# A change to a kernel

A Trainium2 kernel in raw Bass. Each change is traced through the code before it is run; then its result is given, and at the end why.

## The inputs

From the reference program:

~~~python
D_MODEL = 1024
BATCH = 1
SEQ = 256
DEPTH = 1
HEAD_DIM = 64
ROPE_THETA = 10000.0
NORM_EPS = 1e-6
NEG_INF = -1e30
NSA_HEADS = 8
NSA_KV_HEADS = 2
NSA_GROUP = NSA_HEADS // NSA_KV_HEADS
CMP_BLOCK = 32
CMP_STRIDE = 16
SLC_BLOCK = 64
SLC_TOPN = 16
WINDOW = 512
SLC_QBLOCK = 64
WIN_QBLOCK = 128
DSA_HEADS = 8
DSA_KV_RANK = 128
IDX_HEADS = 8
IDX_DIM = 64
DSA_TOPK = 256
DSA_QBLOCK = 128
PEER_HEADS = 8
PEER_KEYS = 128
PEER_EXPERTS = PEER_KEYS * PEER_KEYS
PEER_KEY_DIM = 128
PEER_HALF = PEER_KEY_DIM // 2
PEER_TOPK = 16
PEER_CHUNK = 128
NSA_Q_DIM = NSA_HEADS * HEAD_DIM
NSA_KV_DIM = NSA_KV_HEADS * HEAD_DIM
DSA_Q_DIM = DSA_HEADS * HEAD_DIM
IDX_Q_DIM = IDX_HEADS * IDX_DIM
IN_SPLITS = (NSA_Q_DIM, NSA_KV_DIM, NSA_KV_DIM, NSA_KV_DIM, NSA_KV_DIM, NSA_KV_DIM, NSA_KV_DIM,
             3 * NSA_HEADS, DSA_Q_DIM, DSA_KV_RANK, IDX_Q_DIM, IDX_DIM, IDX_HEADS, 2 * D_MODEL)
D_IN = sum(IN_SPLITS)
kernel_name = "hybrid_nsa_dsa_peer_adaln_block"
def setup_inputs(seed: int = 0) -> dict:
    key = jax.random.key(seed)
    ks = jax.random.split(key, 24)
    L, D = DEPTH, D_MODEL
    nrm = lambda k, shape, std: jax.random.normal(k, shape, jnp.float32) * std
    gain = lambda k, shape: 1.0 + 0.05 * jax.random.normal(k, shape, jnp.float32)
    return {
        "x": nrm(ks[0], (BATCH, SEQ, D), 1.0),
        "c": nrm(ks[1], (BATCH, D), 1.0),
        "ada_w": nrm(ks[2], (L, D, 6 * D), 0.5 * D ** -0.5),
        "ada_b": nrm(ks[3], (L, 6 * D), 0.01),
        "norm1_g": gain(ks[4], (L, D)),
        "w_in": nrm(ks[5], (L, D, D_IN), D ** -0.5),
        "cmp_pos": nrm(ks[6], (L, CMP_BLOCK, HEAD_DIM), 0.1),
        "cmp_w1_k": nrm(ks[7], (L, CMP_BLOCK, HEAD_DIM, HEAD_DIM), (CMP_BLOCK * HEAD_DIM) ** -0.5),
        "cmp_w2_k": nrm(ks[8], (L, HEAD_DIM, HEAD_DIM), HEAD_DIM ** -0.5),
        "cmp_w1_v": nrm(ks[9], (L, CMP_BLOCK, HEAD_DIM, HEAD_DIM), (CMP_BLOCK * HEAD_DIM) ** -0.5),
        "cmp_w2_v": nrm(ks[10], (L, HEAD_DIM, HEAD_DIM), HEAD_DIM ** -0.5),
        "kv_norm_g": gain(ks[11], (L, DSA_KV_RANK)),
        "w_uk": nrm(ks[12], (L, DSA_KV_RANK, HEAD_DIM), DSA_KV_RANK ** -0.5),
        "w_uv": nrm(ks[13], (L, DSA_KV_RANK, HEAD_DIM), DSA_KV_RANK ** -0.5),
        "w_br_nsa": nrm(ks[14], (L, NSA_Q_DIM, D), NSA_Q_DIM ** -0.5),
        "w_br_dsa": nrm(ks[15], (L, DSA_Q_DIM, D), DSA_Q_DIM ** -0.5),
        "w_out": nrm(ks[16], (L, D, D), D ** -0.5),
        "norm2_g": gain(ks[17], (L, D)),
        "peer_wq": nrm(ks[18], (L, D, PEER_HEADS * PEER_KEY_DIM), D ** -0.5),
        "peer_subkeys": nrm(ks[19], (L, PEER_HEADS, 2, PEER_KEYS, PEER_HALF), PEER_HALF ** -0.5),
        "peer_u": nrm(ks[20], (L, PEER_EXPERTS, D), D ** -0.5),
        "peer_v": nrm(ks[21], (L, PEER_EXPERTS, D), 0.5),
        "final_g": gain(ks[22], (D,)),
    }
def setup_inputs(seed=0):
    import zlib
    import numpy as np
    out = dict(_drawn_inputs(seed))
    spreads = {}
    factors = {'ada_b': 4.758,
     'norm1_g': 4.893,
     'cmp_pos': 7.117,
     'cmp_w1_k': 3.693,
     'cmp_w2_k': 3.697,
     'kv_norm_g': 8.0,
     'norm2_g': 3.009}
    for name, (base, spread) in spreads.items():
        noise = np.random.default_rng([zlib.crc32(name.encode()), seed]).standard_normal(out[name].shape)
        drawn = base * np.exp(spread * noise) if base else spread * noise
        out[name] = jnp.asarray(drawn.astype(out[name].dtype))
    for name, factor in factors.items():
        out[name] = (out[name] * factor).astype(out[name].dtype)
    return out
~~~

## The kernel

This version passes the check below. Parts that the changes do not touch are left out, as marked.

~~~python
from contextlib import ExitStack
import concourse.bass as bass
import numpy as np
from concourse import mybir
F32 = mybir.dt.float32
F32R = mybir.dt.float32r
I32 = mybir.dt.int32
U32 = mybir.dt.uint32
ALU = mybir.AluOpType
ACT = mybir.ActivationFunctionType
AX = mybir.AxisListType
P = 128
D = 1024
KT = D // P
T = 256
TT = T // P
DH = 64
HALF = DH // 2
HEADS = 8
# ... lines 20 to 22 left out
CMP_LEN, CMP_STEP = 32, 16
NCMP = T // CMP_STEP - 1
TOPK_DSA = min(256, T // 4)
KEYS = 128
TOPK = 16
SPLITS = (512, 128, 128, 128, 128, 128, 128, 24, 512, 128, 512, 64, 8, 2048)
NAMES = ("q_n", "kc", "vc", "ks", "vs", "kw", "vw", "g_n", "q_d", "ckv", "qi", "ki", "wi", "g_m")
CHUNKS = (("qi",), ("kc", "ks", "kw", "ki", "g_n", "wi"), ("ckv", "vc", "vs", "vw"), ("q_d",), ("q_n",))
START = dict(zip(NAMES, np.cumsum((0,) + SPLITS[:-1]).tolist()))
SIZE = dict(zip(NAMES, SPLITS))
CHUNK_COLS = [sum(SIZE[n] for n in c) for c in CHUNKS]
# ... lines 34 to 57 left out
WSLOTS = 6
# ... lines 59 to 62 left out
SLOT_OF = [POST_SLOT[c] if c in POST_SLOT else n % WSLOTS for n, c in enumerate(LOADS)]
USE_OF = [SLOT_OF[:n].count(SLOT_OF[n]) for n in range(len(LOADS))]
# ... lines 65 to 82 stand in the diff
        jobs.append(("ckv", tt))
    for tt in range(TT):
        jobs.append(("kdvd", tt))
    for r in (4, 5, 6, 7, 8, 9):
# ... lines 87 to 92 stand in the diff
EACH = len(UNITS) // TT
UNIT_GATE = [4 + u if u < EACH else None for u in range(len(UNITS))]
# ... lines 95 to 108 left out
ON_DVE = [v for v in range(FIRST_STEPS) if v % SHARE == SHARE // 2]
# ... lines 110 to 116 stand in the diff
LAST = (STEPS - 2, STEPS - 1)
EARLY_STEPS = 2
FIRST_HALF = STEPS // TT
def build(nc, A, out):
    with ExitStack() as ctx:
        def sb(name, cols, parts=P, dt=F32):
            return ctx.enter_context(nc.sbuf_tensor(name, [parts, cols], dt))
        def sem(name):
            return ctx.enter_context(nc.semaphore(name))
        arena = sb("arena", KEYS * T)
# ... lines 127 to 148 left out
        ident = table("ident")
        x3 = xT[:, :].rearrange("p (k t) -> p k t", k=KT)
        def tiles(t, k):
            return t.rearrange("p (k t) -> p k t", k=k)
        wslot = [t[:, s * WCOLS:(s + 1) * WCOLS] for t in (arena, extra) for s in range(WSLOTS // 2)]
        at = WSLOTS // 2 * WCOLS
# ... lines 155 to 161 stand in the diff
        g2diag = arena[:, at:at + D]
        h2row = [extra[:, 11 * D:12 * D], arena[:, at + 3 * D:at + 4 * D]]
        x1row = [arena[:, at + (4 + tt) * D:at + (5 + tt) * D] for tt in range(TT)]
        sq1 = tiles(arena[:, at + 8 * T:at + 16 * T], KT)
        ada_sum = [arena[:, at + 16 * T + i * 512:at + 16 * T + (i + 1) * 512] for i in range(4)]
# ... lines 167 to 174 stand in the diff
        at += 16 * T
        ckvT = arena[:, at:at + T]
        kdv = arena[:, at + T:at + 2 * T].rearrange("p (a n) -> p a n", a=TT)
        at += 2 * T
        scr = arena[:, at:]
        zv = scr[:, 0:1024].rearrange("p (a n) -> p a n", a=TT)
        zk = scr[:, 1024:1088].rearrange("p (a n) -> p a n", a=TT)
        rope_a = scr[:, 1088:1600]
        rope_b = scr[:, 1600:2112]
# ... lines 184 to 201 stand in the diff
        pcT = [rope_b[:, 256 + i * 128:256 + (i + 1) * 128] for i in range(2)]
        otmp = rq[0]
# ... lines 204 to 217 left out
        at = 96 + 2 * NCAND
# ... lines 219 to 245 left out
        ssb = [ring[:, i * 512:(i + 1) * 512] for i in range(2)]
        pT = [ring[:, 1024 + i * 512:1024 + (i + 1) * 512] for i in range(2)]
        o_nsa = [ring[:, 3072 + i * 512:3072 + (i + 1) * 512] for i in range(2)]
        o_dsa = [rope_a, rope_b]
        BB = [ctx.enter_context(nc.psum_tensor(f"banks{i}", [P, 1024], F32)) for i in range(4)]
        B = [BB[i // 2][:, (i % 2) * 512:(i % 2 + 1) * 512] for i in range(8)]
# ... lines 252 to 260 stand in the diff
        w_in = [sem(f"w_in{s}") for s in range(WSLOTS)]
# ... lines 262 to 269 left out
        roped, job_done, job_out = sem("roped"), sem("job_done"), sem("job_out")
        ck_sum, ck_root, ck_ready = sem("ck_sum"), sem("ck_root"), sem("ck_ready")
        gexp = sem("gexp")
        logit_done, relu_done, relu_used = sem("logit_done"), sem("relu_done"), sem("relu_used")
        blk_ready, hid_done, hid_in, tanh_done = sem("blk_ready"), sem("hid_done"), sem("hid_in"), sem("tanh_done")
# ... lines 275 to 281 stand in the diff
        fill_done, fill_out = sem("fill_done"), sem("fill_out")
        o_ready, ot_done, ot_ready = sem("o_ready"), sem("ot_done"), sem("ot_ready")
# ... lines 284 to 292 left out
        g2_ready = sem("g2_ready")
# ... lines 294 to 311 left out
        def _(sp):
            sp.dma_start(par[:, :], A["par"]).then_inc(par_in, 16)
            sp.dma_start(x3, A["x"].rearrange("(k p) t -> p k t", p=P)).then_inc(x_in, 16)
            for n, (kind, m) in enumerate(LOADS):
# ... lines 316 to 319 left out
                if kind == "win":
                    at = KT * CHUNK_AT[m]
                    dst, src = slot[:, 0:KT * CHUNK_COLS[m]], A["w_in"][:, at:at + KT * CHUNK_COLS[m]]
                else:
                    dst, src = slot, A["w_" + kind][m]
                if kind == "ada" and m < 4:
                    half = WCOLS // 2
                    sp.dma_start(dst[:, 0:half], src[:, 0:half]).then_inc(ada_in[m], 16)
                    dst, src = dst[:, half:], src[:, half:]
# ... lines 329 to 341 left out
            for n in range(TT + 1):
                sp.wait_ge(y_ready, n + 1)
                tt, half = (0, slice(0, D)) if n == 0 else (1, slice((n - 1) * 512, n * 512))
# ... lines 345 to 347 left out
        def _(pe):
# ... lines 349 to 389 left out
            def job(n):
                kind, *what = JOBS[n]
                bank = B[4 + n % 3]
# ... lines 393 to 403 stand in the diff
                    nc.tensor.transpose(bank[:, 0:P], zv[:, tt, 0:P], ident)
                    for g in range(2):
                        last = nc.tensor.transpose(bank[0:DH, (1 + g) * P:(2 + g) * P],
                                                   zv[:, tt, P + g * DH:P + (g + 1) * DH], ident)
                else:
                    tt, = what
                    pe.wait_ge(job_out, n - 1)
                    last = nc.tensor.matmul(bank[:, 0:2 * DH], ckvT[:, tt * P:(tt + 1) * P], wukv, start=True, stop=True)
                last.then_inc(job_done, 1)
            def gate(m):
                w = chunk(pe, "gate", m // 4).rearrange("p (k n) -> p k n", k=KT)
                if m:
                    pe.wait_ge(fill_out, m)
# ... lines 417 to 433 left out
                project_part(1, tt, 4)
# ... lines 435 to 452 stand in the diff
            pe.wait_ge(w1_in, 32)
            pe.wait_ge(blk_ready, 1)
            for v, w1 in enumerate((w1k, w1v)):
                for l in range(CMP_LEN // 2):
# ... lines 457 to 479 stand in the diff
                nc.tensor.transpose(pct_bank[tt][0:HEADS * NCMP, 0:P], pc[:, tt, :], ident).then_inc(pct_done, 1)
            def block_output(tt):
                pe.wait_ge(pct_ready, tt + 1)
                pe.wait_ge(vbd_ready, tt + 1)
                nc.tensor.matmul(B[4][:, :], pcT[tt][0:HEADS * NCMP, :], vbd[0:HEADS * NCMP, :],
                                 start=True, stop=True).then_inc(oc_done, 1)
            pe.wait_ge(job_out, len(JOBS))
            pe.wait_ge(z_read, 10 - 2)
# ... lines 488 to 495 stand in the diff
            block_scores(0)
            gate(2)
# ... lines 498 to 515 stand in the diff
                pe.wait_ge(p_ready, u + 1)
# ... lines 517 to 523 left out
            def unit_output(u):
                b, tt, hp = UNITS[u]
                g = u // 4
                pe.wait_ge(pt_ready, u + 1)
                if hp == 0:
                    if g in (0, 4):
                        pe.wait_ge(oc_read, tt + 1)
# ... lines 531 to 537 stand in the diff
                        else:
                            first = (2 + b) * P + (h // 4) * DH
# ... lines 540 to 542 left out
                                                v, start=(s == 0), stop=(s == tt))
# ... lines 544 to 553 stand in the diff
                    return piece(pe, kind, m).rearrange("p (k n) -> p k n", k=KT)
                return chunk(pe, kind, m // 4).rearrange("p (k n) -> p k n", k=KT)[:, :, (m % 4) * P:(m % 4 + 1) * P]
            def branch(tt, m):
# ... lines 557 to 560 left out
                pe.wait_ge(ot_ready, 2 * (tt + 1))
# ... lines 562 to 602 left out
            def rows(dst, src, tt):
# ... lines 604 to 606 left out
            def value_step(v):
# ... lines 608 to 612 left out
                for half in range(2):
# ... lines 614 to 616 left out
                    if v == STEPS - 1 and half == 0:
                        last.then_inc(first_half_done, 1)
# ... lines 619 to 625 stand in the diff
                    gate(UNIT_GATE[u])
                if 0 <= u - 1 < EACH:
# ... lines 628 to 638 stand in the diff
                mix_out(0, m)
# ... lines 640 to 645 left out
            for m in range(1, KT + 1):
# ... lines 647 to 652 left out
                if m == 3:
                    rows(BB[3], h2, 0).then_inc(h2row_done, 1)
# ... lines 655 to 663 stand in the diff
                    unit_output(UNIT_AT[g - 2 * BEHIND - 2])
# ... lines 665 to 705 left out
        def _(pool):
# ... lines 707 to 738 left out
        def _(act):
            steps = [0]
            def link(ins):
                steps[0] += 1
                ins.then_inc(act_step, 1)
                act.wait_ge(act_step, steps[0])
# ... lines 745 to 764 left out
            nc.scalar.activation(rstd[:, :], B[0][:, 0:T], ACT.Sqrt, bias=eps[:, 0:1], scale=1.0 / D).then_inc(root_ready, 1)
# ... lines 766 to 776 left out
            def job_copy(n):
                kind, *what = JOBS[n]
# ... lines 779 to 816 stand in the diff
                act.wait_ge(fill_done, m + 1)
                for tt in range(TT):
                    last = nc.scalar.activation(gates[tt][:, m, :], B[6 if m else 3][:, tt * P:(tt + 1) * P], ACT.Copy)
                last.then_inc(fill_out, 1)
            act.wait_ge(hid_done, 1)
            gate_copy(0)
            def logit_copy(q):
                ns = (q // 4 + 1) * P
# ... lines 825 to 831 stand in the diff
            def block_copy(tt):
                act.wait_ge(pct_done, tt + 1)
                nc.scalar.activation(pcT[tt][0:HEADS * NCMP, :], pct_bank[tt][0:HEADS * NCMP, 0:P], ACT.Copy).then_inc(pct_ready, 1)
# ... lines 835 to 841 left out
            def unit_exp(u):
                ns = (UNITS[u][1] + 1) * P
                act.wait_ge(s_masked, u + 1)
# ... lines 845 to 849 left out
            def unit_pt(u):
# ... lines 851 to 854 left out
                nc.scalar.activation(pT[u % 2][:, 0:n], B[2 + u % 2][:, 0:n], ACT.Copy).then_inc(pt_ready, 1)
# ... lines 856 to 862 stand in the diff
# ... lines 863 to 866 left out
            def root2(tt):
                act.wait_ge(ssq2_ready, tt + 1)
                nc.scalar.activation(rstd[:, tt * P:(tt + 1) * P], B[2][:, 0:P], ACT.Sqrt, bias=eps[:, 0:1],
                                     scale=1.0 / D).then_inc(root2_ready, 1)
# ... lines 871 to 882 left out
            def h2row_copy(tt):
                act.wait_ge(h2row_done, tt + 1)
                nc.scalar.activation(h2row[tt], (BB[3], BB[0])[tt][:, :], ACT.Copy).then_inc(h2row_out, 1)
# ... lines 886 to 889 left out
            for u in range(EACH + 1):
# ... lines 891 to 894 left out
                if u < EACH:
# ... lines 896 to 906 stand in the diff
# ... lines 907 to 910 left out
            def diagonal(v):
# ... lines 912 to 915 left out
                if v in DVE_NO:
                    nc.scalar.activation(amount[:, v:v + 1], gel[:, v:v + 1], ACT.Copy, scale=weight[:, v:v + 1]).then_inc(amount_ready, 1)
# ... lines 918 to 945 left out
            for g in range(STEPS):
# ... lines 947 to 978 left out
                if g == AT_G2ROW - 1:
                    act.wait_ge(g2_ready, 1)
                    for k in range(KT):
                        nc.scalar.activation(g2diag[:, k * P:(k + 1) * P], ident, ACT.Identity,
                                             scale=mod[:, 5 * KT + k:5 * KT + k + 1]).then_inc(g2diag_ready, 1)
# ... lines 984 to 986 left out
                if g == AT_G2ROW + 3:
                    for k in range(KT):
                        nc.scalar.activation(g2diag[:, k * P:(k + 1) * P], ident, ACT.Identity,
                                             scale=param("gf")[:, k:k + 1]).then_inc(gfdiag_ready, 1)
# ... lines 991 to 1003 left out
        def _(dve):
            steps = [0]
            V = nc.vector
            def link(ins):
                steps[0] += 1
                ins.then_inc(dve_step, 1)
                dve.wait_ge(dve_step, steps[0])
# ... lines 1011 to 1073 left out
            def rope(r):
                c, tt = ROPES[r]
# ... lines 1076 to 1082 stand in the diff
                    dve.wait_ge(z_done, 2 * pos + tt + 1)
                    src = B[(2 * pos + tt) % 4][:, 0:cols]
# ... lines 1085 to 1090 left out
                if r:
                    dve.wait_ge(roped, r)
# ... lines 1093 to 1097 left out
                else:
                    last.then_inc(z_read, 1)
                    read[0] += 1
# ... lines 1101 to 1107 stand in the diff
                rope(r)
# ... lines 1109 to 1113 left out
            for tt in range(TT):
                dve.wait_ge(zv_ready, tt + 1)
                dve.wait_ge(*((ck_sum, tt) if tt else (roped, 4)))
                V.tensor_tensor_reduce(out=rope_a[:, 0:P], in0=zv[:, tt, 0:P], in1=zv[:, tt, 0:P], scale=1.0, scalar=0.0,
                                       op0=ALU.mult, op1=ALU.add, accum_out=small[:, tt:tt + 1]).then_inc(ck_sum, 1)
# ... lines 1119 to 1121 left out
                V.tensor_scalar(zv[:, tt, 0:P], zv[:, tt, 0:P], small[:, 4 + tt:5 + tt], None, ALU.mult).then_inc(ck_ready, 1)
# ... lines 1123 to 1135 stand in the diff
                        last = V.tensor_tensor(dst, src, pos.unsqueeze(1).unsqueeze(1).to_broadcast([DH, 2, NCMP, lh]), ALU.add)
# ... lines 1137 to 1145 left out
            V.tensor_tensor(hid[:, 120:180], hid[:, 60:120], x, ALU.mult).then_inc(hid_in, 1)
# ... lines 1147 to 1149 left out
            V.tensor_copy(hidrep.rearrange("p (g r n) -> p g r n", g=2, r=4),
                          hid[:, 330:360].rearrange("p (g n) -> p g n", g=2).unsqueeze(2).to_broadcast([DH, 2, 4, NCMP])).then_inc(hid_ready, 1)
# ... lines 1152 to 1156 left out
            def score_add(q):
                tt, hp = divmod(q, 4)
# ... lines 1159 to 1165 stand in the diff
                        dve.wait_ge(relu_done, q + 1)
# ... lines 1167 to 1170 left out
                    else:
                        V.scalar_tensor_tensor(sc, r, wh, sc, ALU.mult, ALU.add).then_inc(relu_used, 1)
# ... lines 1173 to 1175 left out
            rows = HEADS * NCMP
            def block_values():
                V.tensor_tensor(vbd[0:rows, :].rearrange("p (h f) -> p h f", h=HEADS),
                                vcmp[0:rows, :].unsqueeze(1).to_broadcast([rows, HEADS, DH]),
                                table("bmask")[0:rows, :].unsqueeze(2).to_broadcast([rows, HEADS, DH]), ALU.mult).then_inc(vbd_ready, 1)
            def block_max(tt):
# ... lines 1182 to 1188 stand in the diff
                dve.wait_ge(cexp_done, tt + 1)
# ... lines 1190 to 1195 left out
                V.tensor_tensor(s, s, csum[:, 0:8].unsqueeze(2).to_broadcast([P, HEADS, NCMP]), ALU.mult).then_inc(pc_ready, 1)
# ... lines 1197 to 1201 left out
                dve.wait_ge(oc_read, tt + 1)
# ... lines 1203 to 1209 stand in the diff
            block_norm(0)
            block_sum(0)
            def finish(g):
# ... lines 1213 to 1219 stand in the diff
                    V.tensor_tensor(o_dsa[tt].rearrange("p (h f) -> p h f", h=HEADS), o,
                                    r.unsqueeze(2).to_broadcast([P, HEADS, DH]), ALU.mult).then_inc(o_read, 1)
                    dve.wait_ge(o_read, g + 1)
                else:
                    link(V.tensor_tensor(r, r, gate3[:, tt, :, BRANCHES[b][3]], ALU.mult))
                    V.tensor_tensor(otmp.rearrange("p (h f) -> p h f", h=HEADS), o,
                                    r.unsqueeze(2).to_broadcast([P, HEADS, DH]), ALU.mult).then_inc(o_read, 1)
                    dve.wait_ge(o_read, g + 1)
                    link(V.tensor_tensor(o_nsa[tt], o_nsa[tt], otmp, ALU.add))
            def unit_mask(u):
                b, tt, hp = UNITS[u]
                ns = (tt + 1) * P
                dve.wait_ge(s_done, u + 1)
                if u >= 2:
                    dve.wait_ge(pt_done, u - 1)
                if u == 0:
# ... lines 1236 to 1242 stand in the diff
                V.tensor_scalar(negmax[:, 2 * (u % 2):2 * (u % 2) + 2], rowmax[:, 2 * (u % 2):2 * (u % 2) + 2], -1.0, None,
                                ALU.mult).then_inc(s_masked, 1)
# ... lines 1245 to 1252 left out
            def heads_done(tt):
                dve.wait_ge(o_read, 3 * (tt + 1))
                V.tensor_copy(small[:, 8:9], small[:, 4:5]).then_inc(o_ready, 1)
# ... lines 1256 to 1264 left out
            def residual(tt, m):
                dve.wait_ge(mo_done, KT * tt + m + 1)
                x = x3[:, m, tt * P:(tt + 1) * P]
                V.scalar_tensor_tensor(x, B[m % 2][:, 0:P], mod[:, 2 * KT + m:2 * KT + m + 1], x, ALU.mult, ALU.add).then_inc(x1_ready, 1)
# ... lines 1269 to 1275 left out
            for u in range(EACH):
# ... lines 1277 to 1279 left out
                for m, k in UNIT_ADA[u]:
# ... lines 1281 to 1293 stand in the diff
            for i in range(4):
# ... lines 1295 to 1525 left out
def first_pieces():
    cols = np.arange(6 * D)
    cols[0:2 * D] = cols[0:2 * D].reshape(2, 4, 2 * P).transpose(1, 0, 2).reshape(-1)
    return cols
def late_pieces(ada_w, w_br, w_out, peer_wq):
    def tiles(w, rows, cols):
        return w[rows, cols].reshape(-1, P, cols.stop - cols.start).transpose(1, 0, 2).reshape(P, D)
# ... lines 1533 to 1537 left out
    return np.stack([source[kind](m, j) for kind, m, j in LATE])
def kernel(**inputs):
# ... lines 1540 to 1544 left out
    def tiles(w):
        return w.reshape(-1, P, w.shape[1]).transpose(1, 0, 2).reshape(P, -1)
# ... lines 1547 to 1552 stand in the diff
        "par": par,
# ... lines 1554 to 1566 stand in the diff
        "subkeys": a["peer_subkeys"][0].transpose(1, 3, 0, 2).reshape(P, HEADS * KEYS),
        "uv": np.concatenate([a["peer_u"][0], a["peer_v"][0]], 1),
# ... lines 1569 to 1580 left out
~~~

## The check

Each version is built for the chip and then run in the instruction-level simulator with its race detector on. The run must end, and the outputs must be finite and agree with the reference within bounds. A version can fail by a data race, a semaphore race, a deadlock, NaN or inf, wrong values, a read of memory that it has not written, or a refusal by the build. The simulator fills memory that was never written with NaN and refuses most reads of bytes that still belong to an earlier tile.

## Change 1, to the kernel above

~~~diff
--- before.py
+++ after.py
@@ -65,18 +65,23 @@
 BEFORE = [max((i for i in range(n) if SLOT_OF[i] == SLOT_OF[n]), default=None) for n in range(len(LOADS))]
 CHUNK_NO = {c: n for n, c in enumerate(LOADS)}
 WCOLS = KT * 512
-QI, QD, QN = 0, 8, 16
-KC, KS, KW, KI, VC, KD = 0, 2, 4, 6, 7, 9
+PAIRS = HEADS // 2
+QI, QD, QN = 0, PAIRS, 2 * PAIRS
+KS, KW, KI, KD = 0, 1, 2, 3
+KC, VC = 0, 2
 ROPES = [(0, 0), (0, 1), (1, 0), (1, 1), (3, 0), (3, 1), ("kd", 0), ("kd", 1), (4, 0), (4, 1)]
 ROPE_HEADS = {0: 8, 1: 7, 3: 8, 4: 8, "kd": 1}
 def transpose_jobs():
     jobs = []
     def heads(r):
         c, tt = ROPES[r]
-        dst, first = {0: ("q", QI), 3: ("q", QD), 4: ("q", QN), 1: ("k", KC), "kd": ("k", KD)}[c]
-        n = ROPE_HEADS[c]
-        for h in range(0, n, 4):
-            jobs.append(("rope", r, h, min(4, n - h), dst, first + h, tt))
+        if c == 1:
+            jobs.append(("rope", r, "c", 0, 2, tt))
+            jobs.append(("rope", r, "k", KS, 3, tt))
+        elif c == "kd":
+            jobs.append(("rope", r, "k", KD, 1, tt))
+        else:
+            jobs.append(("rope", r, "q", {0: QI, 3: QD, 4: QN}[c], PAIRS, tt))
     for r in (0, 1, 2, 3):
         heads(r)
     for tt in range(TT):
@@ -87,6 +92,9 @@
         heads(r)
     return jobs
 JOBS = transpose_jobs()
+CKV_JOB = min(j for j, w in enumerate(JOBS) if w[0] == "ckv")
+KDVD_JOB = min(j for j, w in enumerate(JOBS) if w[0] == "kdvd")
+QN_JOB = min(j for j, w in enumerate(JOBS) if w[0] == "rope" and w[1] == 8)
 BRANCHES = (("slc", QN, KS, 1), ("win", QN, KW, 2), ("dsa", QD, KD, None))
 UNITS = [(b, tt, hp) for tt in range(TT) for b in range(3) for hp in range(HEADS // 2)]
 GROUPS = len(UNITS) // 4
@@ -110,7 +118,7 @@
 ON_PE = [v for v in range(STEPS) if v not in ON_DVE and v != STEPS - 2]
 PE_NO = {v: i for i, v in enumerate(ON_PE)}
 DVE_NO = {v: i for i, v in enumerate(ON_DVE)}
-UNIT_AT = {7 + 3 * i: EACH + i for i in range(EACH)}
+UNIT_AT = {8 + 3 * i: EACH + i for i in range(EACH)}
 AT_OT, AT_BR, AT_OUT, AT_SSQ, AT_WQ, AT_H2ROW = 52, 56, 74, 93, 99, 118
 AT_BLK, AT_X1ROW, AT_G2ROW, AT_OUT0 = 7, 122, 133, 148
 BEHIND = 3
@@ -155,7 +163,7 @@
         hT = tiles(arena[:, at:at + KT * T], KT)
         at += KT * T
         q_at = at
-        q_tile = [tiles(arena[0:DH, at + tt * 24 * P:at + (tt + 1) * 24 * P], 24) for tt in range(TT)]
+        q_tile = [tiles(arena[:, at + tt * 3 * D:at + tt * 3 * D + 3 * PAIRS * P], 3 * PAIRS) for tt in range(TT)]
         oT = tiles(arena[:, at:at + D], KT).rearrange("p (b k) t -> p b k t", b=2)
         q2T = tiles(arena[:, at + D:at + 2 * D], KT)
         sq2 = tiles(arena[:, at + 2 * D:at + 3 * D], KT)
@@ -167,8 +175,9 @@
         at += 24 * T
         g2row = arena[:, at:at + D]
         gfrow = arena[:, at + D:at + 2 * D]
-        kT = tiles(arena[0:DH, at:at + 10 * T], 10)
-        at += 10 * T
+        kT = tiles(arena[:, at:at + 4 * T], 4)
+        kvc = tiles(arena[0:DH, at + 4 * T:at + 8 * T], 4)
+        at += 8 * T
         blk = arena[:, at:at + CMP_LEN * 2 * NCMP].rearrange("p (v l n) -> p v l n", v=2, l=CMP_LEN // 2)
         gates = [tiles(arena[:, at + tt * 16 * P:at + (tt + 1) * 16 * P], 16) for tt in range(TT)]
         sub = [arena[:, at + tt * 2048:at + (tt + 1) * 2048].rearrange("p (s n) -> p s n", n=KEYS) for tt in range(TT)]
@@ -184,18 +193,18 @@
         rq = [scr[:, 2112 + i * 512:2112 + (i + 1) * 512] for i in range(2)]
         hid = scr[0:DH, 3136:3496]
         hidrep = scr[0:DH, 3496:3616]
-        kcmpT = scr[0:DH, 5084:5114]
+        kcmpT = scr[:, 5084:5114]
         csum = best8
         score = scr[:, 3660:4172].rearrange("p (a n) -> p a n", a=TT)
         work = scr[:, 4172:4684].rearrange("p (a n) -> p a n", a=TT)
         wukv = scr[:, 4684:4812]
         vcmp = wukv[:, 0:DH]
-        w2kv = scr[0:DH, 4812:4940]
+        w2kv = scr[0:DH, 5114:5306]
         posT = scr[0:DH, 4940:4972]
         ssig = scr[:, 4972:4972 + TT * 24]
         wis = scr[:, 5020:5020 + TT * HEADS]
         rowsum = scr[:, 5036:5036 + GROUPS * HEADS]
-        assert at + 5114 <= KEYS * T
+        assert at + 5306 <= KEYS * T
         relu = [rope_a, rope_b]
         vbd = rope_a
         pc = rope_b[:, 0:240].rearrange("p (a n) -> p a n", a=TT)
@@ -252,9 +261,10 @@
         acc = [BB[3], BB[2]]
         score_bank = [[BB[1], BB[2]], [BB[1], BB[2]]]
         merge_bank = [[B[4], B[5]], [B[2], B[3]]]
+        turn_bank = [[B[6], B[7]], [B[0], B[1]]]
         o_bank = [B[4], B[5], B[4], B[5], B[4], B[5]]
-        logit_bank = [B[0], B[1], B[2], B[3], B[2], B[3], B[2], B[3]]
-        cs_bank, pct_bank = [B[0], B[4]], [B[2], B[4]]
+        logit_bank = [BB[q % 2] for q in range(4)] + [BB[1 - q % 2] for q in range(4)]
+        cs_bank, pct_bank = [BB[0], BB[2]], [B[2], B[4]]
         logit_relu = [relu[0], relu[1], relu[0], relu[1], ssb[0], ssb[1], ssb[0], ssb[1]]
         par_in, x_in, tab_in, sk_in = sem("par_in"), sem("x_in"), sem("tab_in"), sem("sk_in")
         w1_in, w2_in, out_done = sem("w1_in"), sem("w2_in"), sem("out_done")
@@ -275,7 +285,7 @@
         hid_ready, cmpkv_done, cmpkv_ready = sem("hid_ready"), sem("cmpkv_done"), sem("cmpkv_ready")
         cs_done, cs_in, cexp_done, pc_ready = sem("cs_done"), sem("cs_in"), sem("cexp_done"), sem("pc_ready")
         pct_done, pct_ready, oc_done, oc_read = sem("pct_done"), sem("pct_ready"), sem("oc_done"), sem("oc_read")
-        vbd_ready = sem("vbd_ready")
+        vbd_ready, s_lower = sem("vbd_ready"), sem("s_lower")
         ada_in = [sem(f"ada_in{m}") for m in range(4)]
         s_done, s_masked, p_ready, pt_done = sem("s_done"), sem("s_masked"), sem("p_ready"), sem("pt_done")
         pt_ready, o_unit, o_read = sem("pt_ready"), sem("o_unit"), sem("o_read")
@@ -393,11 +403,14 @@
                 if n >= 3:
                     pe.wait_ge(job_out, n - 2)
                 if kind == "rope":
-                    r, h, count, _, _, _ = what
+                    r, to, first, count, _ = what
                     pe.wait_ge(roped, r + 1)
                     for i in range(count):
-                        last = nc.tensor.transpose(bank[0:DH, i * P:(i + 1) * P],
-                                                   rq[r % 2][:, (h + i) * DH:(h + i + 1) * DH], ident)
+                        if to == "c":
+                            last = nc.tensor.transpose(bank[0:DH, i * P:(i + 1) * P], rq[r % 2][:, i * DH:(i + 1) * DH], ident)
+                        else:
+                            pair = i + (1 if JOBS[n - 1][2:3] == ("c",) else 0)
+                            last = nc.tensor.transpose(bank[:, i * P:(i + 1) * P], rq[r % 2][:, pair * P:(pair + 1) * P], ident)
                 elif kind == "ckv":
                     tt, = what
                     pe.wait_ge(ck_ready, tt + 1)
@@ -435,18 +448,17 @@
             for c in range(2):
                 for tt in range(TT):
                     project_part(c, tt, 6)
-            for n in range(0, 4):
+            for n in range(0, 2):
                 job(n)
             project(2, 2)
-            for n in range(4, 8):
+            for n in range(2, CKV_JOB):
                 job(n)
             project(3, 3)
-            job(8)
-            job(9)
+            for n in range(CKV_JOB, KDVD_JOB):
+                job(n)
             project(4, 4)
             pe.wait_ge(w2_in, 48)
-            first_qn = min(j for j, w in enumerate(JOBS) if w[0] == "rope" and w[1] == 8)
-            for n in range(10, first_qn):
+            for n in range(KDVD_JOB, QN_JOB):
                 job(n)
             pe.wait_ge(z_read, 6)
             gate(0)
@@ -457,23 +469,26 @@
                     last = nc.tensor.matmul(B[7][0:DH, 320 + 64 * v:320 + 64 * v + 2 * NCMP], w1[:, l, :], blk[:, v, l, :],
                                             start=(l == 0), stop=(l == CMP_LEN // 2 - 1))
             last.then_inc(hid_done, 1)
-            for n in range(first_qn, len(JOBS)):
+            for n in range(QN_JOB, len(JOBS)):
                 job(n)
             def logits(q):
                 tt, hp = divmod(q, 4)
                 ns = (tt + 1) * P
-                if q == 3:
+                if q == 1:
                     pe.wait_ge(fill_out, 1)
-                if q >= 6:
+                if q in (2, 3, 6, 7):
                     pe.wait_ge(relu_done, q - 1)
                 for i in range(2):
-                    last = nc.tensor.matmul(logit_bank[q][:, i * ns:(i + 1) * ns], q_tile[tt][:, QI + 2 * hp + i, :],
-                                            kT[:, KI, 0:ns], start=True, stop=True)
+                    rows = slice(i * DH, (i + 1) * DH)
+                    last = nc.tensor.matmul(logit_bank[q][:, i * 512:i * 512 + ns], q_tile[tt][rows, QI + hp, :],
+                                            kT[rows, KI, 0:ns], start=True, stop=True)
                 last.then_inc(logit_done, 1)
             def block_scores(tt):
-                for h in range(HEADS):
-                    last = nc.tensor.matmul(cs_bank[tt][:, h * NCMP:(h + 1) * NCMP], q_tile[tt][:, QN + h, :],
-                                            kcmpT[:, (h // 4) * NCMP:(h // 4 + 1) * NCMP], start=True, stop=True)
+                for hp in range(PAIRS):
+                    for i in range(2):
+                        rows = slice(i * DH, (i + 1) * DH)
+                        last = nc.tensor.matmul(cs_bank[tt][:, i * 512 + hp * NCMP:i * 512 + (hp + 1) * NCMP], q_tile[tt][rows, QN + hp, :],
+                                                kcmpT[rows, i * NCMP:(i + 1) * NCMP], start=True, stop=True)
                 last.then_inc(cs_done, 1)
             def block_turn(tt):
                 pe.wait_ge(pc_ready, tt + 1)
@@ -488,8 +503,8 @@
             for q in range(4):
                 logits(q)
             pe.wait_ge(hid_ready, 1)
-            nc.tensor.matmul(B[7][0:DH, P:P + 2 * NCMP], w2kv[:, 0:DH], hid[:, 300:330], start=True, stop=True)
-            nc.tensor.matmul(B[7][0:HEADS * NCMP, T:T + DH], hidrep, w2kv[:, DH:2 * DH], start=True, stop=True).then_inc(cmpkv_done, 1)
+            nc.tensor.matmul(B[7][:, P:P + 2 * NCMP], w2kv[:, 0:2 * DH], hid[:, 300:330], start=True, stop=True)
+            nc.tensor.matmul(B[7][0:HEADS * NCMP, T:T + DH], hidrep, w2kv[:, 2 * DH:3 * DH], start=True, stop=True).then_inc(cmpkv_done, 1)
             gate(1)
             pe.wait_ge(cmpkv_ready, 1)
             pe.wait_ge(relu_done, 4)
@@ -498,18 +513,23 @@
             block_turn(0)
             gate(3)
             block_output(0)
-            def unit_scores(u):
+            def unit_scores(u, i):
                 b, tt, hp = UNITS[u]
                 ns = (tt + 1) * P
                 _, q0, k0, _ = BRANCHES[b]
-                if u >= 2:
+                if i == 0 and tt == 0 and u >= 1:
+                    pe.wait_ge(s_masked, u)
+                if i == 0 and tt == 1:
                     pe.wait_ge(s_masked, u - 1)
-                for i in range(2):
-                    h = 2 * hp + i
-                    kh = k0 if b == 2 else k0 + h // 4
-                    last = nc.tensor.matmul(B[u % 2][:, i * ns:(i + 1) * ns], q_tile[tt][:, q0 + h, :],
-                                            kT[:, kh, 0:ns], start=True, stop=True)
-                last.then_inc(s_done, 1)
+                if i == 1 and tt == 1:
+                    pe.wait_ge(s_lower, u - EACH + 1)
+                rows = slice(i * DH, (i + 1) * DH)
+                dst = B[i][:, 0:ns] if tt == 0 else B[u % 2][:, i * ns:(i + 1) * ns]
+                last = nc.tensor.matmul(dst, q_tile[tt][rows, q0 + hp, :], kT[rows, k0, 0:ns], start=True, stop=True)
+                if i == 1:
+                    last.then_inc(s_done, 1)
+                elif tt == 1:
+                    last.then_inc(s_lower, 1)
             def unit_transposes(u):
                 _, tt, _ = UNITS[u]
                 ns = (tt + 1) * P
@@ -531,7 +551,7 @@
                     if g >= 2:
                         pe.wait_ge(o_read, g - 1)
                 for i in range(2):
-                    h = 2 * hp + i
+                    h = PAIRS * i + hp
                     for s in range(tt + 1):
                         if b == 2:
                             v = kdv[:, s, DH:2 * DH]
@@ -544,10 +564,13 @@
                 last.then_inc(o_unit, 1)
             def turn_outputs(tt):
                 pe.wait_ge(o_ready, tt + 1)
+                if tt == 0:
+                    pe.wait_ge(g2_ready, 1)
+                    pe.wait_ge(fill_out, 16)
                 for b in range(2):
                     src = (o_nsa, o_dsa)[b][tt]
                     for k in range(4):
-                        last = nc.tensor.transpose(B[b][:, k * P:(k + 1) * P], src[:, k * P:(k + 1) * P], ident)
+                        last = nc.tensor.transpose(turn_bank[tt][b][:, k * P:(k + 1) * P], src[:, k * P:(k + 1) * P], ident)
                     last.then_inc(ot_done, 1)
             def columns(kind, tt, m):
                 if tt:
@@ -619,7 +642,8 @@
                 last.then_inc(v_used, 1)
             for u in range(EACH + 2):
                 if u < EACH:
-                    unit_scores(u)
+                    unit_scores(u, 0)
+                    unit_scores(u, 1)
                 if u in ADA_AT:
                     ada(ADA_AT[u])
                 if u < EACH:
@@ -628,11 +652,9 @@
                     unit_transposes(u - 1)
                 if u >= 2:
                     unit_output(u - 2)
-            logits(4)
-            logits(5)
+            for q in range(4, 8):
+                logits(q)
             turn_outputs(0)
-            logits(6)
-            logits(7)
             for m in range(KT):
                 branch(0, m)
             for m in range(KT):
@@ -655,9 +677,12 @@
             pe.wait_ge(sub_ready, HEADS)
             for g in range(STEPS + 1):
                 if g in UNIT_AT:
-                    unit_scores(UNIT_AT[g])
+                    assert g - 1 in PE_NO
+                    unit_scores(UNIT_AT[g], 0)
                 if g - 1 in PE_NO and g - 1 >= EARLY_STEPS:
                     value_step(g - 1)
+                if g in UNIT_AT:
+                    unit_scores(UNIT_AT[g], 1)
                 if g - BEHIND - 2 in UNIT_AT:
                     unit_transposes(UNIT_AT[g - BEHIND - 2])
                 if g - 2 * BEHIND - 2 in UNIT_AT:
@@ -779,38 +804,38 @@
                 bank = B[4 + n % 3]
                 act.wait_ge(job_done, n + 1)
                 if kind == "rope":
-                    r, _, count, to, head, tt = what
-                    dst = q_tile[tt][:, head:head + count, :] if to == "q" else kT[:, head:head + count, tt * P:(tt + 1) * P]
-                    last = nc.scalar.activation(dst, bank[0:DH, 0:count * P].rearrange("p (h t) -> p h t", h=count), ACT.Copy)
+                    r, to, first, count, tt = what
+                    dst = (q_tile[tt][:, first:first + count, :] if to == "q" else
+                           (kT if to == "k" else kvc)[:, first:first + count, tt * P:(tt + 1) * P])
+                    src = bank[0:DH, 0:count * P] if to == "c" else bank[:, 0:count * P]
+                    last = nc.scalar.activation(dst, src.rearrange("p (h t) -> p h t", h=count), ACT.Copy)
                 elif kind == "ckv":
                     tt, = what
-                    nc.scalar.activation(kT[:, VC:VC + 2, tt * P:(tt + 1) * P],
+                    nc.scalar.activation(kvc[:, VC:VC + 2, tt * P:(tt + 1) * P],
                                          bank[0:DH, P:3 * P].rearrange("p (h t) -> p h t", h=2), ACT.Copy)
                     last = nc.scalar.activation(ckvT[:, tt * P:(tt + 1) * P], bank[:, 0:P], ACT.Identity, scale=param("kvg"))
                 else:
                     tt, = what
                     last = nc.scalar.activation(kdv[:, tt, :], bank[:, 0:2 * DH], ACT.Copy)
                 last.then_inc(job_out, 1)
-            for n in range(0, 4):
+            for n in range(0, 2):
                 job_copy(n)
             for tt in range(TT):
                 act.wait_ge(z_done, 4 + tt + 1)
                 nc.scalar.activation(zv[:, tt, :], B[tt][:, :], ACT.Copy).then_inc(zv_ready, 1)
-            for n in range(4, 8):
+            for n in range(2, CKV_JOB):
                 job_copy(n)
             for tt in range(TT):
                 act.wait_ge(ck_sum, tt + 1)
                 nc.scalar.activation(small[:, 2 + tt:3 + tt], small[:, tt:tt + 1], ACT.Sqrt,
                                      bias=eps[:, 0:1], scale=1.0 / P).then_inc(ck_root, 1)
-            for n in range(8, len(JOBS) - 4):
+            for n in range(CKV_JOB, QN_JOB):
                 job_copy(n)
             nc.scalar.activation(small[:, 9:10], eps[:, 0:1], ACT.Tanh)
-            for n in range(len(JOBS) - 4, len(JOBS) - 2):
-                job_copy(n)
+            job_copy(QN_JOB)
             act.wait_ge(hid_in, 1)
             nc.scalar.activation(hid[:, 120:180], hid[:, 120:180], ACT.Tanh, scale=float(np.sqrt(2.0 / np.pi))).then_inc(tanh_done, 1)
-            for n in range(len(JOBS) - 2, len(JOBS)):
-                job_copy(n)
+            job_copy(QN_JOB + 1)
             act.wait_ge(zk_ready, 2)
             nc.scalar.activation(ssig.rearrange("p (a n) -> p a n", a=TT), zk[:, :, 0:24], ACT.Exp, scale=-1.0).then_inc(gexp, 1)
             def gate_copy(m):
@@ -825,7 +850,9 @@
                 act.wait_ge(logit_done, q + 1)
                 if q >= 2:
                     act.wait_ge(relu_used, q - 1)
-                nc.scalar.activation(logit_relu[q][:, 0:2 * ns], logit_bank[q][:, 0:2 * ns], ACT.Relu, scale=DH ** -0.5).then_inc(relu_done, 1)
+                nc.scalar.activation(logit_relu[q][:, 0:2 * ns].rearrange("p (i n) -> p i n", i=2),
+                                     logit_bank[q][:, :].rearrange("p (i n) -> p i n", i=2)[:, :, 0:ns],
+                                     ACT.Relu, scale=DH ** -0.5).then_inc(relu_done, 1)
             def block_exp(tt):
                 act.wait_ge(cs_in, tt + 1)
                 nc.scalar.activation(pc[:, tt, :], pc[:, tt, :], ACT.Exp, scale=DH ** -0.5).then_inc(cexp_done, 1)
@@ -856,7 +883,7 @@
             def turn_copies(tt):
                 for b in range(2):
                     act.wait_ge(ot_done, 2 * tt + b + 1)
-                    nc.scalar.activation(oT[:, b, :, :], B[b][:, :].rearrange("p (k t) -> p k t", k=4), ACT.Copy).then_inc(ot_ready, 1)
+                    nc.scalar.activation(oT[:, b, :, :], turn_bank[tt][b][:, :].rearrange("p (k t) -> p k t", k=4), ACT.Copy).then_inc(ot_ready, 1)
             def open_gates(tt):
                 for i in range(KT // 2):
                     g = gates[tt].rearrange("p (b m) t -> p b m t", b=2)[:, :, 2 * i:2 * i + 2, :]
@@ -896,11 +923,9 @@
                     gate_copy(UNIT_GATE[u])
             act.wait_ge(fill_out, 16)
             open_gates(0)
-            logit_copy(4)
-            logit_copy(5)
+            for q in range(4, 8):
+                logit_copy(q)
             turn_copies(0)
-            logit_copy(6)
-            logit_copy(7)
             open_gates(1)
             nc.scalar.activation(small[:, 9:10], eps[:, 0:1], ACT.Sqrt)
             for k in range(KT):
@@ -1076,7 +1101,7 @@
                 n = ROPE_HEADS[c]
                 cols = n * DH
                 if c == "kd":
-                    dve.wait_ge(job_out, 10 + tt + 1)
+                    dve.wait_ge(job_out, KDVD_JOB + tt + 1)
                     src = kdv[:, tt, 0:DH]
                 else:
                     pos = c
@@ -1101,7 +1126,10 @@
                     dve.wait_ge(z_read, read[0])
                 if r >= 2:
                     dve.wait_ge(job_done, 1 + max(j for j, w in enumerate(JOBS) if w[0] == "rope" and w[1] == r - 2))
-                V.tensor_tensor(rq[r % 2][:, 0:cols], rope_a[:, 0:cols], rope_b[:, 0:cols], ALU.add).then_inc(roped, 1)
+                last = V.tensor_tensor(rq[r % 2][:, 0:cols], rope_a[:, 0:cols], rope_b[:, 0:cols], ALU.add)
+                if c in (1, "kd"):
+                    last = V.tensor_tensor(rq[r % 2][:, cols:cols + DH], rope_a[:, cols - DH:cols], rope_b[:, cols - DH:cols], ALU.add)
+                last.then_inc(roped, 1)
             read = [0]
             dve.wait_ge(tab_in, 16)
             for r in range(2):
@@ -1123,13 +1151,13 @@
             dve.wait_ge(ck_ready, 2)
             for r in range(4, 8):
                 rope(r)
-            dve.wait_ge(job_out, 10)
+            dve.wait_ge(job_out, KDVD_JOB)
             dve.wait_ge(w2_in, 48)
             for v, first in enumerate((KC, VC)):
                 for half in range(2):
                     for odd in range(2):
                         lh = CMP_STEP // 2
-                        src = kT[:, first:first + 2, half * CMP_STEP:half * CMP_STEP + NCMP * CMP_STEP].rearrange(
+                        src = kvc[:, first:first + 2, half * CMP_STEP:half * CMP_STEP + NCMP * CMP_STEP].rearrange(
                             "p g (n l o) -> p g n l o", l=lh, o=2)[:, :, :, :, odd]
                         dst = blk[odd * DH:(odd + 1) * DH, v, half * lh:(half + 1) * lh, :].rearrange("p l (g n) -> p g n l", g=2)
                         pos = posT[:, half * CMP_STEP:(half + 1) * CMP_STEP].rearrange("p (l o) -> p l o", o=2)[:, :, odd]
@@ -1159,7 +1187,7 @@
                 ns = (tt + 1) * P
                 sc = score[:, tt, 0:ns]
                 for i in range(2):
-                    h = 2 * hp + i
+                    h = PAIRS * i + hp
                     r = logit_relu[q][:, i * ns:(i + 1) * ns]
                     wh = wis[:, tt * HEADS + h:tt * HEADS + h + 1]
                     if i == 0:
@@ -1182,7 +1210,9 @@
                 dve.wait_ge(cs_done, tt + 1)
                 s = pc[:, tt, :].rearrange("p (h n) -> p h n", h=HEADS)
                 add = table("cmp_add").rearrange("p (a n) -> p a n", a=TT)[:, tt, :].unsqueeze(1).to_broadcast([P, HEADS, NCMP])
-                link(V.tensor_tensor(s, cs_bank[tt][:, 0:rows].rearrange("p (h n) -> p h n", h=HEADS), add, ALU.add))
+                link(V.tensor_tensor(s.rearrange("p (i h) n -> p i h n", i=2),
+                                     cs_bank[tt][:, :].rearrange("p (i n) -> p i n", i=2)[:, :, 0:PAIRS * NCMP].rearrange("p i (h n) -> p i h n", h=PAIRS),
+                                     add.rearrange("p (i h) n -> p i h n", i=2), ALU.add))
                 link(V.tensor_reduce(csum[:, 0:8], s, AX.X, ALU.max))
                 V.tensor_tensor(s, s, csum[:, 0:8].unsqueeze(2).to_broadcast([P, HEADS, NCMP]), ALU.subtract).then_inc(cs_in, 1)
             def block_norm(tt):
@@ -1203,7 +1233,7 @@
             for q in range(4):
                 score_add(q)
             dve.wait_ge(cmpkv_done, 1)
-            V.tensor_copy(kcmpT, B[7][0:DH, P:P + 2 * NCMP]).then_inc(cmpkv_ready, 1)
+            V.tensor_copy(kcmpT, B[7][:, P:P + 2 * NCMP]).then_inc(cmpkv_ready, 1)
             link(V.tensor_copy(vcmp[0:rows, :], B[7][0:rows, T:T + DH]))
             block_values()
             block_max(0)
@@ -1213,7 +1243,8 @@
                 b, tt, _ = UNITS[4 * g]
                 dve.wait_ge(o_unit, 4 * g + 4)
                 r = recip[:, 0:HEADS]
-                link(V.tensor_scalar(r, rowsum[:, g * HEADS:(g + 1) * HEADS], 1e-30, None, ALU.max))
+                link(V.tensor_scalar(r.rearrange("p (i j) -> p i j", i=2), rowsum[:, g * HEADS:(g + 1) * HEADS].rearrange("p (j i) -> p i j", i=2),
+                                     1e-30, None, ALU.max))
                 link(V.reciprocal(r, r))
                 o = o_bank[g][:, :].rearrange("p (h f) -> p h f", h=HEADS)
                 if b == 2:
@@ -1236,7 +1267,8 @@
                     dve.wait_ge(pct_ready, 1)
                 for i in range(2):
                     mask = work[:, tt, 0:ns] if b == 2 else table("cmask")[:, T - ns:T]
-                    last = V.tensor_tensor_reduce(out=ssb[u % 2][:, i * ns:(i + 1) * ns], in0=B[u % 2][:, i * ns:(i + 1) * ns], in1=mask,
+                    src = B[i][:, 0:ns] if tt == 0 else B[u % 2][:, i * ns:(i + 1) * ns]
+                    last = V.tensor_tensor_reduce(out=ssb[u % 2][:, i * ns:(i + 1) * ns], in0=src, in1=mask,
                                                   scale=DH ** -0.5, scalar=-3.0e38, op0=ALU.add, op1=ALU.max,
                                                   accum_out=rowmax[:, 2 * (u % 2) + i:2 * (u % 2) + i + 1])
                 link(last)
@@ -1281,13 +1313,13 @@
                     ada_step(m, k)
                 if u >= 6 and (u - 6) % 4 == 0:
                     finish((u - 6) // 4)
-            finish(2)
-            heads_done(0)
             dve.wait_ge(ada_done, 12)
             link(V.tensor_tensor(mod[:, 2 * KT:6 * KT], B[7][:, 2 * KT:6 * KT], param("ada_b")[:, 2 * KT:6 * KT], ALU.add))
             link(V.tensor_scalar(scale2[:, :], mod[:, 4 * KT:5 * KT], 1.0, None, ALU.add))
             V.tensor_tensor(scale2[:, :], scale2[:, :], param("g2"), ALU.mult).then_inc(g2_ready, 1)
             dve.wait_ge(g2_ready, 1)
+            finish(2)
+            heads_done(0)
             dve.wait_ge(fill_done, 16)
             for q in range(4, 8):
                 score_add(q)
@@ -1547,6 +1579,9 @@
     def blocks(w):
         return np.stack([tiles(w[:, i:i + 512]) for i in range(0, w.shape[1], 512)])
     w_in = a["w_in"][0]
+    def columns(n):
+        w = w_in[:, START[n]:START[n] + SIZE[n]]
+        return w.reshape(D, 2, PAIRS, DH).transpose(0, 2, 1, 3).reshape(D, -1) if n in ("q_n", "q_d", "qi") else w
     par = np.concatenate([feature_tiles(a["c"][0]), feature_tiles(a["ada_b"][0]), feature_tiles(a["norm1_g"][0]),
                           feature_tiles(a["norm2_g"][0]), feature_tiles(a["final_g"]), a["kv_norm_g"][0][:, None]], 1)
     arrays = {
@@ -1554,13 +1589,13 @@
         "tab": constants(),
         "x": a["x"][0].T,
         "w_ada": blocks(a["ada_w"][0][:, first_pieces()]),
-        "w_in": np.concatenate([tiles(np.concatenate([w_in[:, START[n]:START[n] + SIZE[n]] for n in c], 1)) for c in CHUNKS], 1),
+        "w_in": np.concatenate([tiles(np.concatenate([columns(n) for n in c], 1)) for c in CHUNKS], 1),
         "w_gate": blocks(w_in[:, START["g_m"]:]),
         "w_br": np.stack([tiles(a["w_br_nsa"][0]), tiles(a["w_br_dsa"][0])]),
         "w_out": blocks(a["w_out"][0]),
         "w_wq": blocks(a["peer_wq"][0]),
         "w_ukv": np.concatenate([a["w_uk"][0], a["w_uv"][0]], 1),
-        "cmp_w2": np.concatenate([a["cmp_w2_k"][0], a["cmp_w2_v"][0]], 1),
+        "cmp_w2": np.concatenate([a["cmp_w2_k"][0], a["cmp_w2_k"][0], a["cmp_w2_v"][0]], 1),
         "cmp_pos": a["cmp_pos"][0].T,
         "cmp_w1_k": a["cmp_w1_k"][0].reshape(CMP_LEN // 2, P, DH).transpose(1, 0, 2),
         "cmp_w1_v": a["cmp_w1_v"][0].reshape(CMP_LEN // 2, P, DH).transpose(1, 0, 2),
~~~

### Trace

1. Hunks in order.
- Constants: q tiles go to head pairs (`QI, QD, QN = 0, 4, 8`), k tiles to KS, KW, KI, KD = 0..3, with a new `kvc` holding KC and VC. Transpose jobs are regrouped and job-number names added.
- `UNIT_AT` starts at 8. `q_tile` and `kT` take 128 partitions; `kcmpT` and `w2kv` are resized.
- `turn_bank`, `logit_bank` and `cs_bank` change; `s_lower` is new.
- PE: job transposes, job ranges, logits, block scores, cmp projection, split `unit_scores`, head order, `turn_outputs` waits, loop order.
- ACT: job copies, relu copy shape, turn copies, order.
- DVE: kd waits, duplicate rope write, `kvc` source, score order, block max, `finish`, mask source, g2 before `finish(2)`.
- Host: permuted q columns, doubled `cmp_w2_k`.

2. Space. `at` is 3*4096 = 12288 columns, hT brings 14336, `24 * T` brings 20480, `8 * T` brings 22528, `16 * T` brings 26624, and `2 * T` brings 27136. Adding 5306 gives 32442, against 32768. In bytes that is 129768 of 131072, inside the arena, and the assert holds. `g2row` and `gfrow` fill 2D = 8T exactly, ending where `blk` starts. `w2kv` at 5114:5306 starts where `kcmpT` ends. Its DMA line is left out; its three loads still total 48.

3. Jobs. The list is 0,1 (qi); 2 c, 3 k, 4 c, 5 k; 6,7 ckv; 8,9 kdvd; 10,11 q_d; 12,13 kd; 14,15 q_n. So CKV_JOB=6, KDVD_JOB=8, QN_JOB=14. PE runs 0-1, 2-5, 6-7, 8-13, 14-15; ACT runs the same ranges in order, with job 14 before `hid_in` and 15 after the tanh. For kdvd, `job_out, n - 1` at n=8 asks 7, meaning job 6 is copied, and at n=9 asks 8. The kd rope asks 9 and 10. The blk gather asks 8, so jobs 0..7 are out, which covers kc and vc.

4. Does `JOBS[n - 1][2:3] == ("c",)` pick the right pairs? Job 0 looks at JOBS[-1], whose slice is ("q",), giving 0. Job 3 looks at a "c" job, giving pairs 1, 2, 3: columns 128:512. Job 12 looks at q_d's job 11, giving 0. Columns 448:512 come from the duplicate add of ki (cols=448), and 64:128 from that of kd (cols=64). The semaphore is on the second add of a FIFO engine, so both are written before the transpose reads.

5. Head mapping. `reshape(D, 2, PAIRS, DH).transpose(0, 2, 1, 3)` puts heads j and j+4 side by side. Rows 0:64 are head hp, rows 64:128 are head 4+hp. ks and kw pairs hold group 0 low and group 1 high, matching h//4; ki and kd are duplicated. `score_add` and `unit_output` use `PAIRS * i + hp`. `finish` maps rowsum column 2j+i to r column 4i+j, consistent with eight columns per group written two per unit. The rowsum write is left out.

6. Row tiles in one bank. The Trainium skill's PSUM page says different row tiles must not write one bank at the same time. Logits put i=0 in the even bank and i=1 in the odd; block scores do likewise; tt=0 units use B[0] and B[1]. For tt=1 both halves are in B[u % 2]: i=0 carries `s_lower`, i=1 waits for `u - EACH + 1`, so u=12 asks 1, u=18 asks 7, u=23 asks 12. Each value is met by that unit's own completed lower matmul.

7. Bank reuse by logits. q0 takes B0/B1 after z_read 8. q1 takes B2/B3 after fill_out 1 frees B3. q2 asks relu_done 1, q3 asks 2. q4 in BB[1] follows `unit_output(11)`, which needs pt_ready 12. q5 in BB[0] follows p_ready 12, which needs s_masked 12. q6 asks relu_done 5, q7 asks 6. The ranges copied, `[:, :, 0:ns]`, are the ranges written.

8. tt=0 units. Unit 0 overwrites cs_bank[0], read before pc_ready, on which `block_turn(0)` waits. Unit 1 asks s_masked 1, unit 11 asks 11. Can this tighter wait lock? mask(u-1) needs s_done u and pt_done u-2, both issued by PE iteration u-1 or earlier. DVE's ada steps and `finish` follow the mask: `finish(0)` after mask(6) asks o_unit 4, given in iteration 5; `finish(1)` after mask(10) asks 8, given in iteration 9. No cycle.

9. Moved g2 block. PE's `turn_outputs(0)` writes B6 and B7. B7's ada sums are read before g2_ready, and B6's gate copies end at fill_out 16; both are awaited. DVE reaches g2_ready without anything from `turn_outputs`. Before it, logits(7) asks relu_done 6. ACT's copy 6 asks relu_used 5 from score_add(4), which follows `finish(2)` (o_unit 12, given) and fill_done 16 (given). `branch` waits for ot_ready 2, and ACT issues logit copies 4-7 before turn copies, so B0-B3 are free.

10. Compression. `w2kv[:, 0:128]` against K=64 hid gives 128 partitions of B7 at 128:158, both halves equal; the v matmul uses columns 128:192 and K=64, the same row tile. `kcmpT` copies all 128 partitions and each half reads its own group. Block max reads [P,2,4,15] over two banks: three free dimensions, as the blk add already has, and one PSUM input only.

11. Second-pass cs uses B4 and B5; B5 is new. Its users before the steps are the transpose jobs with `n % 3` equal to 1, group 1, `merge_bank[0]` and the `BB[2]` of `score_bank`; the lines that use the last two are left out. The first tt=1 output comes at g=8+8=16 and waits oc_read 2. That shows no conflict in print.

12. `assert g - 1 in PE_NO`: values are 7, 10, .., 40. SHARE is left out. SHARE of 6 puts v%6==3 on DVE, which clears these, while 7+3i would have hit 9; SHARE of 3 would fail. The shift by one fits the former. The last output is at 41+8=49, before AT_OT=52.

13. Aliases. oT and q2T overlay q_tile[0], whose readers all precede `turn_outputs(0)`. q_tile[1] at 3D..4.5D lies within its old span, below x1row's and h2row's late writes. Job banks keep the distance-3 wait.

14. Weighing: no fault is found in printed lines. The riskiest new access is the tt=1 upper matmul into the lower's bank, closed by `pe.wait_ge(s_lower, u - EACH + 1)`. Remaining doubts are the hidden SHARE and the guard on B5. The forecast is a pass.

Verdict before the run: it passes the check (chance of passing: 80 in 100).

### Result

The version passed the check.

## Why change 1 passed

A near version failed with a data race:

~~~text
PsumBankConflict: PSUM bank conflict (core 0): PE WRITE(banks0) and the earlier PE WRITE(banks0) both use PSUM bank 0, partitions 0-31, and nothing orders them: the earlier instruction is PE instruction #693 and engine PE is only synchronized with PE instructions through #674. PSUM collision: two Tensor Engine matmuls from different row tiles (stationary operands at SBUF partitions 0 and 64, tiling mode 64x128) write the same PSUM bank quadrant (partitions 0-127 and 0-127) without ordering. The PE array runs different row tiles of one tiling mode concurrently; on trn2 this is NRT error 1004 (PSUM_COLLISION) at 4 or more fp32 columns per matmul and silently wrong sums at 1-2 columns.
[cut]
~~~

From that version to this one:

~~~diff
--- before.py
+++ after.py
@@ -286,5 +286,5 @@
         cs_done, cs_in, cexp_done, pc_ready = sem("cs_done"), sem("cs_in"), sem("cexp_done"), sem("pc_ready")
         pct_done, pct_ready, oc_done, oc_read = sem("pct_done"), sem("pct_ready"), sem("oc_done"), sem("oc_read")
-        vbd_ready = sem("vbd_ready")
+        vbd_ready, s_lower = sem("vbd_ready"), sem("s_lower")
         ada_in = [sem(f"ada_in{m}") for m in range(4)]
         s_done, s_masked, p_ready, pt_done = sem("s_done"), sem("s_masked"), sem("p_ready"), sem("pt_done")
@@ -522,4 +522,6 @@
                 if i == 0 and tt == 1:
                     pe.wait_ge(s_masked, u - 1)
+                if i == 1 and tt == 1:
+                    pe.wait_ge(s_lower, u - EACH + 1)
                 rows = slice(i * DH, (i + 1) * DH)
                 dst = B[i][:, 0:ns] if tt == 0 else B[u % 2][:, i * ns:(i + 1) * ns]
@@ -527,4 +529,6 @@
                 if i == 1:
                     last.then_inc(s_done, 1)
+                elif tt == 1:
+                    last.then_inc(s_lower, 1)
             def unit_transposes(u):
                 _, tt, _ = UNITS[u]
~~~

The riskiest place is a pass-1 unit (tt == 1). Its two heads now come from partition halves 0-63 and 64-127 of `q_tile` and `kT`, so they are two row tiles, yet both write one bank: `B[u % 2][:, i * ns:(i + 1) * ns]`. The columns are disjoint, but the PSUM page forbids concurrent writes from different row tiles to one bank and leaves the ordering to software.

The lower matmul does `last.then_inc(s_lower, 1)` on itself, and the upper one first does `pe.wait_ge(s_lower, u - EACH + 1)`. With EACH = 12, unit 12 asks 1 and unit 23 asks 12, each met only by that unit's own lower matmul.

The near version differs only in this semaphore, increment and wait. Its message names two PE writes to bank 0, stationary operands at partitions 0 and 64, nothing ordering them. The pair is likely the halves of an even pass-1 unit. For the checker, the `value_step` issued between the halves did not order them. Message and skill page agree (not run on a chip).

Elsewhere the halves are kept apart by bank: `B[i]` for tt == 0, and offset `i * 512` for logits and block scores.

The trace in hindsight. The forecast was right, and step 6 decided it.

Step 11 is false: "The first tt=1 output comes at g=8+8=16 and waits oc_read 2". That output is u = 12, group 3. `if g in (0, 4)` skips it; its printed wait is `o_read` 2. The `oc_read` 2 wait belongs to u = 16, issued at g = 28.

Step 13 is false: "below x1row's and h2row's late writes". `q_tile[1]` spans 3D to 4.5D, `h2row[1]` 3D to 4D and `x1row[0]` 4D to 5D, so they overlap. Time separates them: the last scores come at g = 41, the rows near 118 and 122.

Steps 11 and 12 rested on left-out lines (the last uses of B5, `SHARE`). The pass settles both for the checker.

To carry over. When heads are packed on partition halves so that matmuls become different row tiles of one tiling mode, check every pair that writes one PSUM bank quadrant: it needs separate banks, or a wait or an explicit drain that covers the first matmul's completion, since disjoint columns and queue order do not suffice.
